# A change to a kernel

A Trainium2 kernel in Tile. Each change is traced through the code before it is run; then its result is given, and at the end why.

## The inputs

From the reference program:

~~~python
D_MODEL = 1024
BATCH = 1
SEQ = 2048
DEPTH = 1
GLA_HEADS = 4
GLA_DK = 64
GLA_DV = 128
GLA_KEY_W = GLA_HEADS * GLA_DK
GLA_VAL_W = GLA_HEADS * GLA_DV
GLA_GATE_RANK = 16
GLA_GATE_NORMALIZER = 16.0
GLA_CHUNK = 64
POOL_GROUPS = 4
POOL_WINDOWS = (2, 4, 8, 16)
POOL_W = D_MODEL // 2
POOL_GW = POOL_W // POOL_GROUPS
IN_WIDTHS = (GLA_KEY_W, GLA_KEY_W, GLA_VAL_W, GLA_VAL_W, GLA_GATE_RANK, POOL_W, D_MODEL, D_MODEL)
D_IN = sum(IN_WIDTHS)
N_GROUPS = 4
EXPERTS_PER_GROUP = 8
N_EXPERTS = N_GROUPS * EXPERTS_PER_GROUP
TOP_K_IN_GROUP = 2
D_EXPERT = 256
MOE_BLOCK = 128
NORM_EPS = 1e-6
kernel_name = "hybrid_gla_pool_hmoe_block"
_drawn_inputs = setup_inputs
def setup_inputs(seed: int = 0) -> dict:
    key = jax.random.key(seed)
    ks = jax.random.split(key, 24)
    L, D = DEPTH, D_MODEL
    nrm = lambda k, shape, s: jax.random.normal(k, shape, jnp.float32) * s
    return {
        "x": nrm(ks[0], (BATCH, SEQ, D), 1.0),
        "norm1_g": 1.0 + nrm(ks[1], (L, D), 0.05),
        "w_in": nrm(ks[2], (L, D, D_IN), D ** -0.5),
        "w_alpha_up": nrm(ks[3], (L, GLA_GATE_RANK, GLA_KEY_W), GLA_GATE_RANK ** -0.5),
        "b_alpha": nrm(ks[4], (L, GLA_KEY_W), 0.1),
        "gla_norm_g": 1.0 + nrm(ks[5], (L, GLA_VAL_W), 0.05),
        "w_gla_branch": nrm(ks[6], (L, GLA_VAL_W, D), GLA_VAL_W ** -0.5),
        "pool_w": nrm(ks[7], (L, POOL_GROUPS, POOL_GW, POOL_GW), POOL_GW ** -0.5),
        "pool_scale": 1.0 + nrm(ks[8], (L, POOL_W), 0.05),
        "w_pool_branch": nrm(ks[9], (L, POOL_W, D), POOL_W ** -0.5),
        "w_out": nrm(ks[10], (L, D, D), D ** -0.5),
        "norm2_g": 1.0 + nrm(ks[11], (L, D), 0.05),
        "w_router_group": nrm(ks[12], (L, D, N_GROUPS), D ** -0.5),
        "b_router_group": nrm(ks[13], (L, N_GROUPS), 0.01),
        "w_router_expert": nrm(ks[14], (L, N_GROUPS, D, EXPERTS_PER_GROUP), D ** -0.5),
        "b_router_expert": nrm(ks[15], (L, N_GROUPS, EXPERTS_PER_GROUP), 0.01),
        "w_exp_gate": nrm(ks[16], (L, N_EXPERTS, D, D_EXPERT), D ** -0.5),
        "w_exp_up": nrm(ks[17], (L, N_EXPERTS, D, D_EXPERT), D ** -0.5),
        "w_exp_down": nrm(ks[18], (L, N_EXPERTS, D_EXPERT, D), D_EXPERT ** -0.5),
        "norm_f_g": 1.0 + nrm(ks[19], (D,), 0.05),
    }
def setup_inputs(seed=0):
    import zlib
    import numpy as np
    out = dict(_drawn_inputs(seed))
    spreads = {}
    factors = {'b_router_group': 6.509, 'b_router_expert': 4.598}
    for name, (base, spread) in spreads.items():
        noise = np.random.default_rng([zlib.crc32(name.encode()), seed]).standard_normal(out[name].shape)
        drawn = base * np.exp(spread * noise) if base else spread * noise
        out[name] = __import__('jax').numpy.asarray(drawn.astype(out[name].dtype))
    for name, factor in factors.items():
        out[name] = (out[name] * factor).astype(out[name].dtype)
    return out
~~~

## The kernel

This version passes the check below. Parts that the changes do not touch are left out, as marked.

~~~python
from contextlib import ExitStack
import numpy as np
import concourse.bass as bass
from concourse import mybir
F32 = mybir.dt.float32
F16 = mybir.dt.float16
BF16 = mybir.dt.bfloat16
I32 = mybir.dt.int32
AF = mybir.ActivationFunctionType
OP = mybir.AluOpType
AX = mybir.AxisListType
PSUM = bass.MemoryType.PSUM
D = 1024
KT = 8
TB = 512
TT = TB // 128
NE = 32
RW = 56
CAP = 128 + RW
PW = 1024
EPS = 1e-6
WSC = 64.0
ASC = 16.0
# ... lines 24 to 40 stand in the diff
        self.pp = e(tc.tile_pool(name="pp", bufs=1, space=PSUM))
        self.mix = ExitStack()
        m = self.mix.enter_context
        self.early = ExitStack()
        self.ce = self.early.enter_context(tc.tile_pool(name="ce", bufs=1))
# ... lines 46 to 54 stand in the diff
        return self.pp.tile([128, 512], F32, name="acc", bufs=4)
    def aux(self):
        return self.pp.tile([128, 512], F32, name="aux", bufs=4)
    def auxh(self):
        return self.pp.tile([128, 1024], F16, name="auxh", tag="aux", bufs=4)
    def consts(self):
        nc, cp, A = self.nc, self.cp, self.A
        V, S, P = nc.vector, nc.scalar, nc.gpsimd
        self.g1 = self.ce.tile([128, D], F32, name="g1r")
        nc.sync.dma_start(self.g1, A["g1r"].to_broadcast([128, D]))
        V.tensor_scalar(self.g1, self.g1, ASC, None, op0=OP.mult)
        self.mhalf = cp.tile([128, 16], F32, name="mhalf")
# ... lines 67 to 69 left out
        self.ident = cp.tile([128, 128], F32, name="ident")
        V.tensor_scalar(self.ident, dif, 0.0, None, op0=OP.is_equal)
        self.identh = cp.tile([128, 128], F16, name="identh")
        V.tensor_copy(self.identh, self.ident)
    def consts2(self):
        nc, cp, A = self.nc, self.cp, self.A
        V, S, P = nc.vector, nc.scalar, nc.gpsimd
        dif = self.dif
        self.cst = cp.tile([128, 10], F32, name="cst")
        nc.sync.dma_start(self.cst, A["cst"])
        self.caus = self.ce.tile([128, 128], I32, name="caus")
        V.tensor_scalar(self.caus, dif, 0.0, None, op0=OP.is_ge)
        self.tri = self.cx.tile([128, 128], BF16, name="tri")
        V.tensor_scalar(self.tri, dif, 0.0, None, op0=OP.is_gt)
        self.onesb = cp.tile([128, 128], BF16, name="onesb")
        V.memset(self.onesb, 1.0)
        self.rmask = self.ce.tile([128, TB], BF16, name="rmask")
# ... lines 87 to 97 stand in the diff
        t1 = cp.tile([128, 16], F32, name="t1")
        P.iota(t1, pattern=[[1, 16]], base=1, channel_multiplier=0, allow_small_or_imprecise_dtypes=True)
        self.ratio = cp.tile([128, 4, 16], F32, name="ratio")
# ... lines 101 to 106 left out
        self.wau = self.ce.tile([128, 256], F32, name="wau")
        nc.sync.dma_start(self.wau, A["wau"])
        self.wa = self.small_split("wa", A["wa"], 256)
        self.pw = self.small_split("pw", A["pw"], 512)
        self.wr = self.small_split("wr", A["wr"], 288)
        self.brow = self.cx.tile([128, 36], F32, name="brow")
        nc.sync.dma_start(self.brow, A["brow"].to_broadcast([128, 36]))
        self.St = [[self.ce.tile([128, 256], F32, name=f"S{p}{i}") for i in range(2)] for p in range(2)]
# ... lines 115 to 117 left out
        self.sT = [self.ce.tile([128, 512], F32, name=f"sT{i}") for i in range(2)]
        for i in range(2):
            P.memset(self.sT[i], 0.0)
        self.halo = cp.tile([128, 4, 16], F32, name="halo")
        V.memset(self.halo, 0.0)
        self.nsc = 0
        self.route_consts()
# ... lines 125 to 173 stand in the diff
        if dma:
            for i in range(2):
                getattr(nc, self.TQ).dma_start(dst(i), hh[i], transpose=True)
            return
        for i in range(2):
            pt = self.auxh()
            for k in range(KT):
                nc.tensor.transpose(pt[:, k * 128:(k + 1) * 128], hh[i][:, k * 128:(k + 1) * 128], self.identh)
            p3 = pt.rearrange("p (k t) -> p k t", k=KT)
            if i == 0:
                nc.scalar.activation(dst(i), p3, AF.Copy)
            else:
                nc.vector.tensor_copy(dst(i), p3)
    def x_load(self, b, t):
# ... lines 188 to 201 stand in the diff
        rhs = rhs or self.hT
        n = len(rhs)
        for k in range(n):
            for i, (a, c) in enumerate(self.PASSES):
                nc.tensor.matmul(ps, w(a, k), rhs[k][:, c], start=k == 0 and i == 0, stop=k == n - 1 and i == 2)
    def chunk(self, i):
        w = self.wsplit(self.A["wm"][i])
        return lambda a, k: w[:, a, k * 128:(k + 1) * 128]
    def p1a(self):
        nc = self.nc
        hT = self.hTn
        pa = self.aux()
        seq = [(k, a, c) for k in range(KT) for a, c in self.PASSES]
        for n, (k, a, c) in enumerate(seq):
            j = n % 4
            nc.tensor.matmul(pa[32 * j:32 * j + 32, :], self.wa[a][:, k * 32:(k + 1) * 32], hT[k][:, c],
                             start=n < 4, stop=n >= len(seq) - 4, tile_position=(0, 32 * j))
        asb = self.tmp()
# ... lines 220 to 226 stand in the diff
        for p in range(2):
            z = self.aux()
            nc.tensor.matmul(z, self.wau[:, p * 128:(p + 1) * 128], asb, start=True, stop=True)
            zs.append(z)
        for p in range(2):
            z = zs[p]
            ba = self.ba[:, p:p + 1]
            e = self.tmp()
            nc.scalar.activation(e, z, AF.Abs, bias=ba)
            nc.scalar.activation(e, e, AF.Exp, scale=-1.0)
            nc.scalar.activation(e, e, AF.Ln, bias=1.0)
            la = self.tmp()
            nc.vector.tensor_scalar(la, z, ba, 0.0, op0=OP.add, op1=OP.min)
            nc.vector.tensor_tensor(la, la, e, op=OP.subtract)
# ... lines 241 to 247 stand in the diff
            s = 1.0 / 16.0
            nc.scalar.activation(E[0], d, AF.Exp, scale=s)
            nc.scalar.activation(E[1], d, AF.Exp, scale=-s)
            nc.scalar.activation(E[2], B, AF.Exp, scale=s)
            d = self.tmp()
            d3 = d.rearrange("p (s t) -> p s t", s=TT)
            nc.vector.tensor_tensor(d3, B3, B3[:, :, 127:128].to_broadcast([128, TT, 128]), op=OP.subtract)
            nc.scalar.activation(E[3], d, AF.Exp, scale=-s)
            dec = self.xe.tile([128, TT, 1], F32, name="dec", bufs=4)
            nc.vector.tensor_copy(dec, E[2].rearrange("p (s t) -> p s t", s=TT)[:, :, 127:128])
            self.E.append(E)
            self.dec.append(dec)
    def p2q(self, p):
        nc = self.nc
        E = self.E[p]
        ps = self.acc()
        self.proj(self.chunk(Q0 + p), ps)
        qs = DSC * 0.125
        nc.vector.scalar_tensor_tensor(E[0], ps, qs, E[0], op0=OP.mult, op1=OP.mult)
        nc.vector.scalar_tensor_tensor(E[2], ps, qs, E[2], op0=OP.mult, op1=OP.mult)
    def p2k(self, p):
        nc = self.nc
        E = self.E[p]
        ps = self.acc()
        self.proj(self.chunk(K0 + p), ps)
        nc.vector.scalar_tensor_tensor(E[3], ps, DSC, E[3], op0=OP.mult, op1=OP.mult)
        nc.vector.scalar_tensor_tensor(E[1], ps, DSC, E[1], op0=OP.mult, op1=OP.mult)
    def p2t(self, p):
        nc = self.nc
# ... lines 277 to 283 stand in the diff
        nc = self.nc
        for k in range(KT):
            for i, (a, c) in enumerate(self.PASSES):
                nc.tensor.matmul(ps, lhs[k][:, c, t * 128:(t + 1) * 128], w[k // 2][:, a, (k % 2) * 512:(k % 2 + 1) * 512],
                                 start=k == 0 and i == 0, stop=k == KT - 1 and i == 2)
# ... lines 289 to 305 stand in the diff
        par = self.nsc % 2
        S0 = [self.St[p][par] for p in range(2)]
        S1 = [self.St[p][1 - par] for p in range(2)]
# ... lines 309 to 311 left out
        pq = [self.aux(), self.aux()]
        for p in range(2):
            for h in range(2):
                r = slice(h * 64, (h + 1) * 64)
                nc.tensor.matmul(pq[h][:, p * 128:(p + 1) * 128], self.E[p][1][r, c], self.E[p][0][r, c], start=True,
# ... lines 317 to 327 left out
        for p in range(2):
            for h in range(2):
                r = slice(h * 64, (h + 1) * 64)
                q = slice(h * 128, (h + 1) * 128)
                nc.vector.scalar_tensor_tensor(S1[p][r, q], S0[p][r, q], self.dec[p][r, s, :],
                                               pi[r, p * 128:(p + 1) * 128], op0=OP.mult, op1=OP.add)
        return S0, sT
    def gla_b(self, s, S0, sT):
        nc = self.nc
        c = slice(s * 128, (s + 1) * 128)
        v = self.v[s]
        po = self.aux()
        for p in range(2):
            nc.tensor.matmul(po[:, p * 256:(p + 1) * 256], self.E[p][2][:, c], S0[p], start=True, stop=False)
# ... lines 342 to 365 stand in the diff
        w = 2 << g
# ... lines 367 to 373 stand in the diff
        if b == 0:
# ... lines 375 to 429 stand in the diff
        nc = self.nc
        if t == 0:
            self.L = self.x2.tile([128, TT, 36], F32, name="L", bufs=1)
        pl = self.aux()
        for k in range(KT):
            for i, (a, c) in enumerate(self.PASSES):
                nc.tensor.matmul(pl[:, :36], h2[a][:, k], self.wr[c][:, k * 36:(k + 1) * 36],
                                 start=k == 0 and i == 0, stop=k == KT - 1 and i == 2)
        nc.vector.scalar_tensor_tensor(self.L[:, t], pl[:, :36], DSC, self.brow, op0=OP.mult, op1=OP.add)
# ... lines 439 to 490 stand in the diff
        def logits(t):
            self.logits(t, h2[t])
        def mm(t, hf):
# ... lines 494 to 500 stand in the diff
            s, n = self.weights(0), self.weights(1)
            for i in (0, 1, 3, 4):
                self.split1(s, i)
# ... lines 504 to 522 stand in the diff
            logits(3)
            self.route(b, 2, 1)
            self.route(b, 3, 1)
            self.mid.close()
            self.mq = self.ctx.enter_context(self.tc.tile_pool(name="mq", bufs=1))
            self.gf = self.mq.tile([128, D], F32, name="gfr")
            self.nc.sync.dma_start(self.gf, self.A["gfr"].to_broadcast([128, D]))
# ... lines 530 to 552 stand in the diff
    def route_consts(self):
        nc, cp = self.nc, self.cp
        V, P = nc.vector, nc.gpsimd
        self.c32 = cp.tile([128, 32], F32, name="c32")
        P.iota(self.c32, pattern=[[-1, 32]], base=32, channel_multiplier=0, allow_small_or_imprecise_dtypes=True)
        self.i32 = cp.tile([128, 32], F32, name="i32")
        P.iota(self.i32, pattern=[[1, 32]], base=0, channel_multiplier=0, allow_small_or_imprecise_dtypes=True)
        self.tok1 = cp.tile([128, self.NTT], F32, name="tok1")
        P.iota(self.tok1, pattern=[[128, self.NTT]], base=1, channel_multiplier=1, allow_small_or_imprecise_dtypes=True)
        self.slot = cp.tile([128, 256], F32, name="slot")
# ... lines 563 to 585 left out
    def rt(self, shape, dt=F32):
# ... lines 587 to 593 left out
        nc.vector.tensor_reduce(m, x, axis=AX.X, op=OP.max)
        k = self.rt(shape)
        nc.vector.tensor_tensor(k, x, m.to_broadcast(shape), op=OP.is_equal)
        nc.vector.tensor_tensor(k, k, cnt[:, None, :].to_broadcast(shape), op=OP.mult)
        m2 = self.rt(shape[:2] + [1])
        nc.vector.tensor_reduce(m2, k, axis=AX.X, op=OP.max)
        oh = self.rt(shape)
        nc.vector.tensor_tensor(oh, k, m2.to_broadcast(shape), op=OP.is_equal)
        return oh, m
    def route(self, b, t0=0, TT=TT):
        nc = self.nc
        V, S = nc.vector, nc.scalar
        L = self.L[:, t0:t0 + TT]
# ... lines 607 to 618 left out
        V.tensor_tensor(ohb, oh1, oh2, op=OP.add)
# ... lines 620 to 635 left out
        V.tensor_tensor(d, gl, gm.to_broadcast([128, TT, 4]), op=OP.subtract)
        e, f = self.rt([128, TT, 4]), self.rt([128, TT, 4])
        S.activation(e, d, AF.Sigmoid)
        S.activation(f, d, AF.Sigmoid, scale=-1.0)
        V.reciprocal(f, f)
        V.tensor_tensor(e, e, f, op=OP.mult)
        pg = self.rt([128, TT, 1])
        V.tensor_reduce(pg, e, axis=AX.X, op=OP.add)
        V.reciprocal(pg, pg)
        dl = self.rt([128, TT, 1])
        V.tensor_tensor(dl, m1, m2, op=OP.subtract)
        w2 = self.rt([128, TT, 2])
        S.activation(w2[:, :, 0:1], dl, AF.Sigmoid)
        self.end = [S.activation(w2[:, :, 1:2], dl, AF.Sigmoid, scale=-1.0).ins]
        V.tensor_tensor(fld[:, :, :, 1], w2, pg.to_broadcast([128, TT, 2]), op=OP.mult)
        sg = self.rt([128, TT, 1])
        V.tensor_tensor(sg, ex[:, :, 0:1], ex[:, :, 1:2], op=OP.is_lt)
        V.tensor_scalar(sg, sg, 2.0, -1.0, op0=OP.mult, op1=OP.add)
        V.tensor_tensor(fld[:, :, 0, 0:1], self.tok1[:, tb, None], sg, op=OP.mult)
        V.tensor_scalar(fld[:, :, 1, 0:1], fld[:, :, 0, 0:1], -1.0, None, op0=OP.mult)
        for i, oh in enumerate((oh1, oh2)):
            q = self.rt([128, TT, 32])
            V.tensor_tensor(q, oh, pr3, op=OP.mult)
# ... lines 659 to 665 stand in the diff
                Ak = self.x2.tile([128, 256], F32, name="Ak", bufs=2)
                V.tensor_scalar(Ak, self.slot, rk[:, t, i:i + 1], None, op0=OP.is_equal)
                st, sp = t == 0 and i == 0, t == TT - 1 and i == 1
                nc.tensor.matmul(pm[:, :64], Ak[:, :128], Bk[:, t].rearrange("p f e -> p (f e)"), start=st, stop=sp)
                for h in range(2):
                    rhs = Bk[:, t].rearrange("p f (c h e) -> p (f c) h e", h=2, e=8)[:, :, h]
                    nc.tensor.matmul(pe[h][:64, :32], Ak[:, 128 + 64 * h:192 + 64 * h], rhs, start=st, stop=sp)
        for T, p in ((self.Tm, pm[:, :64]), (self.Tr[0], pe[0][:64, :32]), (self.Tr[1], pe[1][:64, :32])):
            T2 = T.rearrange("p f e -> p (f e)")
            V.tensor_tensor(T2, T2, p, op=OP.add)
    def tables(self):
        mp, V = self.mp, self.nc.vector
# ... lines 678 to 690 left out
        V.tensor_scalar(t, self.tab[1][3], 2.0, None, op0=OP.mult)
# ... lines 692 to 694 left out
    def spill(self):
        nc, mp = self.nc, self.mp
        V = nc.vector
        T = lambda name, sh=[32], dt=F32: mp.tile([128] + sh, dt, name="s" + name)
        pc = self.aux()
# ... lines 700 to 714 left out
        V.tensor_tensor_scan(self.ct, one, self.nt, 0.0, op0=OP.mult, op1=OP.add)
# ... lines 716 to 723 left out
        for _, _, l, _ in self.tab:
# ... lines 725 to 727 left out
        V = self.nc.vector
# ... lines 729 to 743 left out
    def moe(self):
        tc = self.tc
        self.mp = self.ctx.enter_context(tc.tile_pool(name="mp", bufs=1))
# ... lines 747 to 761 left out
        E = mybir.EngineType
# ... lines 763 to 774 left out
    DM, TQ = (False, True, True, 2), "sync"
# ... lines 776 to 781 left out
    def load(self, src, down):
        f = self.mq.tile([128, PW], F32, name="msd", bufs=self.BSD) if down else self.mw.tile([128, PW], F32, name="mst", bufs=self.BST)
        self.nc.sync.dma_start(f, src)
        return f
# ... lines 786 to 794 left out
    def split(self, s):
        for i in self.ORDER:
            self.split1(s, i)
# ... lines 798 to 807 left out
    def rows(self, s, i):
        P = s["P"]
        ii, w, l, _ = self.tab[i == 2]
        c = P // 2 + P % 2 * 8 if i == 2 else s["e"][i]
        dst, ix = (self.out.rearrange("n (h c) -> (n h) c", h=2), self.half) if i == 2 else (self.out, ii)
# ... lines 813 to 821 left out
    def mo_x(self, s, i):
        nc, mp, P, H = self.nc, self.mp, s["P"], s["H"][i]
# ... lines 824 to 826 left out
        if i < 2:
            for a in range(2):
                pt = self.auxh()
# ... lines 830 to 851 left out
    def base(self, s, i):
        P = s["P"]
# ... lines 854 to 874 left out
        for o, ps in ((0, pg), (1, pu)):
# ... lines 876 to 882 left out
    def mo_act(self, s, h):
        nc, mp = self.nc, self.mp
        pg, pu = s["ps"][h]
        sg = mp.tile([128, 2 * CAP], F32, name="sg", bufs=2)
        nc.scalar.activation(sg, pg, AF.Sigmoid, scale=DSC)
        nc.vector.scalar_tensor_tensor(sg, pg, DSC, sg, op0=OP.mult, op1=OP.mult)
# ... lines 889 to 900 left out
    def mo_out(self, s, i, x, w):
        nc = self.nc
        for hf in range(2):
# ... lines 904 to 908 left out
            xh = x[:, hf * 512:(hf + 1) * 512]
# ... lines 910 to 912 left out
        ps = self.acc()
# ... lines 914 to 920 left out
        nc.vector.scalar_tensor_tensor(x, ps, w, x, op0=OP.mult, op1=OP.add)
    def finish(self, s, i):
        nc = self.nc
        x, o, _, l, nl = s["X"][i]
# ... lines 925 to 934 left out
        P = s["P"]
# ... lines 936 to 953 left out
    def overflow(self):
        nc, tc = self.nc, self.tc
        V = nc.vector
# ... lines 957 to 960 left out
        with tc.For_i(0, n):
# ... lines 962 to 985 left out
            pt = self.aux()
# ... lines 987 to 992 left out
            ii, w, _, _ = self.columns(tb, "o", mp)
# ... lines 994 to 1003 left out
            for a in range(2):
                pt = self.auxh()
# ... lines 1006 to 1014 left out
            V.tensor_scalar(self.it, self.it, 1.0, None, op0=OP.add)
        n = nc.values_load(self.tot[0:1, 1:2], min_val=0, max_val=nt, skip_runtime_bounds_check_because="0 or all tiles")
        with tc.For_i(0, n) as t:
            x = self.mxs[0]
            rows = self.out[bass.ds(t * 128, 128)]
            nc.sync.dma_start(x, rows)
            y, r = self.rstd(x)
            V.scalar_tensor_tensor(y, x, r, self.gf, op0=OP.mult, op1=OP.mult)
            nc.sync.dma_start(rows, y)
def hybrid(tc, A, out, NTOK=2048, cap=CAP, dbg=None):
    nc = tc.nc
# ... lines 1026 to 1036 stand in the diff
        tail = []
        for b in range(m.NB):
            tail = m.block(b, tail)
        m.mix.close()
        m.moe()
def layout(i):
    f = lambda a: np.asarray(a)
    w_in = f(i["w_in"])[0]
    def chan(w):
# ... lines 1046 to 1055 stand in the diff
    up = np.concatenate([up, np.zeros_like(up)] * 4, axis=0)
    col = lambda x: x.reshape(-1, 128).T
    wr = np.concatenate([f(i["w_router_group"])[0], f(i["w_router_expert"])[0].transpose(1, 0, 2).reshape(D, 32)], axis=1)
    we = np.concatenate([f(i["w_exp_gate"])[0].reshape(NE, 8, 128, 256).transpose(0, 2, 1, 3).reshape(NE, 128, 2048),
                         f(i["w_exp_up"])[0].reshape(NE, 8, 128, 256).transpose(0, 2, 1, 3).reshape(NE, 128, 2048),
                         f(i["w_exp_down"])[0].reshape(NE, 2, 128, 1024).transpose(0, 2, 1, 3).reshape(NE, 128, 2048)],
# ... lines 1062 to 1069 stand in the diff
        "wr": wr.reshape(8, 128, 36).transpose(1, 0, 2).reshape(128, 288),
        "brow": np.concatenate([f(i["b_router_group"])[0].ravel(), f(i["b_router_expert"])[0].ravel()])[None],
        "cst": np.concatenate([col(f(i["gla_norm_g"])[0]), col(f(i["pool_scale"])[0]),
                               col(f(i["b_alpha"])[0])], axis=1),
# ... lines 1074 to 1078 left out
    return {k: np.ascontiguousarray(v) for k, v in A.items()}
# ... lines 1080 to 1091 left out
~~~

## The check

Each version is built for the chip and then run in the instruction-level simulator with its race detector on. The run must end, and the outputs must be finite and agree with the reference within bounds. A version can fail by a data race, a semaphore race, a deadlock, NaN or inf, wrong values, a read of memory that it has not written, or a refusal by the build. The simulator fills memory that was never written with NaN and refuses most reads of bytes that still belong to an earlier tile. Tile gives a tile its slot at its first write; tiles of one tag take their slots in the order in which the code first writes them, while other ready work may be reordered; a deadlock over slots is found when the kernel is built. The race detector takes semaphore waits and drains, with what follows from them, as order. Queue order serves between TensorE's matmuls and transposes, except in the row-tile case below; on another engine it does not order a compute instruction's write after an earlier compute instruction's read, whatever the distance. It also counts as data races, when nothing orders them, two engines on one PSUM bank and 32-partition quadrant, reads included; two matmuls from different row tiles of one tiling mode into one bank and quadrant; and two Pool instructions in which different Q7 cores both read or both write the same 16 partitions, the cores being counted from each operand's start partition. A wait on an engine's compute instruction covers its earlier compute instructions. Most reads of SBUF or PSUM bytes last written under another tensor's name are refused, padding included.

## Change 1, to the kernel above

~~~diff
--- before.py
+++ after.py
@@ -24,17 +24,18 @@
 DSC = 1.0 / (WSC * ASC)
 BIG = 1.0e30
 OOB = 16384.0
-Q0, K0, U0, GG0, GP0, BR0, NCH = 0, 2, 4, 8, 16, 24, 32
-V0, R0, O0, NMV = 0, 4, 8, 16
+Q0, K0, U0 = 0, 2, 4
+V0, R0, GG0, GP0, O0, BG0, BP0 = 0, 4, 8, 16, 24, 32, 36
 class Mixer:
     def __init__(self, ctx, tc, A, NTOK, cap, out):
         self.ctx, self.tc, self.nc, self.A = ctx, tc, tc.nc, A
         self.NTOK, self.NB, self.cap, self.out = NTOK, NTOK // TB, cap, out
         self.NTT = NTOK // 128
         self.pools()
-        self.xl = [self.x_load(0, 0)]
+        self.xl = {0: self.x_load(0, 0)}
         self.consts()
-        self.xl += [self.x_load(0, t) for t in range(1, TT)]
+        for t in (2, 1, 3):
+            self.xl[t] = self.x_load(0, t)
     def pools(self):
         tc, e = self.tc, self.ctx.enter_context
         self.cp = e(tc.tile_pool(name="cp", bufs=1))
@@ -46,9 +47,7 @@
         self.xe = self.early.enter_context(tc.tile_pool(name="xe", bufs=1))
         self.cx = m(tc.tile_pool(name="cx", bufs=1, side="right"))
         self.x2 = m(tc.tile_pool(name="x2", bufs=1, side="right"))
-        self.xp = m(tc.tile_pool(name="xp", bufs=1, side="right"))
         self.mid = ExitStack()
-        self.vr = self.mid.enter_context(tc.tile_pool(name="vr", bufs=1, side="right"))
         self.wp = self.mid.enter_context(tc.tile_pool(name="wp", bufs=1, side="right"))
         self.H = tc.dram_tile([self.NTOK, 2, D], F16, name="h2d")
     def acc(self):
@@ -87,11 +86,12 @@
         V.memset(self.rmask, 1.0)
         for s in range(TT):
             V.memset(self.rmask[:, s * 128:s * 128 + 1], 0.0)
-        self.gg = cp.tile([128, 4], F32, name="gg")
-        V.tensor_scalar(self.gg, self.cst[:, 0:4], ASC, None, op0=OP.mult)
         self.ps = cp.tile([128, 4], F32, name="ps")
         V.tensor_scalar(self.ps, self.cst[:, 4:8], DSC * ASC, None, op0=OP.mult)
         self.ba = self.cst[:, 8:10]
+        self.ggr = self.ce.tile([128, 512], F32, name="ggr")
+        nc.sync.dma_start(self.ggr, A["ggr"].to_broadcast([128, 512]))
+        V.tensor_scalar(self.ggr, self.ggr, ASC, None, op0=OP.mult)
         self.g2 = self.cx.tile([128, D], F32, name="g2r")
         nc.sync.dma_start(self.g2, A["g2r"].to_broadcast([128, D]))
         V.tensor_scalar(self.g2, self.g2, ASC, None, op0=OP.mult)
@@ -125,49 +125,53 @@
     def small_split(self, name, src, n):
         nc = self.nc
         cx = self.cx if name == "wr" else self.ce
-        f = self.wp.tile([128, 1024], F32, name="wst", bufs=3)
+        f = self.wp.tile([128, 1024], F32, name="wst", bufs=self.NST)
         nc.sync.dma_start(f[:, :n], src)
         h = cx.tile([128, n], F16, name=name + "h")
         l = cx.tile([128, n], F16, name=name + "l")
         nc.scalar.activation(h, f[:, :n], AF.Copy, scale=WSC)
         nc.vector.scalar_tensor_tensor(l, f[:, :n], WSC, h, op0=OP.mult, op1=OP.subtract)
         return h, l
+    def stage(self, src):
+        f = self.wp.tile([128, 1024], F32, name="wst", bufs=self.NST)
+        self.nc.sync.dma_start(f, src)
+        return f
     def wsplit(self, src):
-        nc = self.nc
-        f = self.wp.tile([128, 1024], F32, name="wst", bufs=3)
-        nc.sync.dma_start(f, src)
-        w = self.wp.tile([128, 2, 1024], F16, name="wh", bufs=9)
+        return self.halves(self.stage(src))
+    def halves(self, f):
+        nc = self.nc
+        w = self.wp.tile([128, 2, 1024], F16, name="wh", bufs=self.NWH)
         nc.scalar.activation(w[:, 0], f, AF.Copy, scale=WSC)
         nc.vector.scalar_tensor_tensor(w[:, 1], f, WSC, w[:, 0], op0=OP.mult, op1=OP.subtract)
         return w
-    def tmp(self):
-        return self.x2.tile([128, TB], F32, name="tmp", bufs=5)
+    def et(self, shape=(128, TB), dt=F32):
+        return self.xe.tile(list(shape), dt, name="et", bufs=self.NET)
+    def bt(self, shape=(128, TB), dt=F32):
+        return self.x2.tile(list(shape), dt, name="bt", bufs=self.NBT)
+    tmp = bt
+    NST, NWH, NET, NBT = 6, 7, 18, 16
     def rms(self, ss, n, cnt):
         nc = self.nc
         r = self.x2.tile([128, 16], F32, name="rms", bufs=6)
         nc.vector.tensor_scalar(r[:, :n], ss, 1.0 / cnt, EPS, op0=OP.mult, op1=OP.add)
         nc.gpsimd.tensor_tensor(r[:, :n], r[:, :n], self.mhalf[:, :n], op=OP.pow)
         return r
-    def transposed_pair(self, dst, src_tiles, cols, gain):
-        nc = self.nc
-        pt = self.aux()
-        for i, x in enumerate(src_tiles):
-            nc.tensor.transpose(pt[:, i * 128:(i + 1) * 128], x[:, cols], self.ident)
-        nc.scalar.activation(dst[:, 0], pt, AF.Copy, scale=gain)
-        nc.vector.scalar_tensor_tensor(dst[:, 1], pt, gain, dst[:, 0], op0=OP.mult, op1=OP.subtract)
     def normed(self, x, g, store=None, quick=False):
         nc = self.nc
-        j = self.x2.tile([128, D], F16, name="junk", tag="tmp", bufs=5)
+        j = self.bt([128, D], F16)
         s = self.x2.tile([128, 1], F32, name="nss", bufs=4)
         nc.scalar.activation(j, x, AF.Square, accum_out=s)
         r = self.rms(s, 1, D)
         nc.vector.scalar_tensor_tensor(x, x, r[:, 0:1], g, op0=OP.mult, op1=OP.mult)
-        hh = [self.x2.tile([128, D], F16, name="hh", bufs=5) for _ in range(2)]
-        nc.scalar.activation(hh[0], x, AF.Copy)
-        (nc.vector if quick else nc.gpsimd).tensor_tensor(hh[1], x, hh[0], op=OP.subtract)
+        hh = self.hilo(x, nc.vector if quick else nc.gpsimd)
         if store is not None:
             for i in range(2):
                 nc.gpsimd.dma_start(store[:, i, :], hh[i])
+        return hh
+    def hilo(self, x, eng):
+        hh = [self.bt([128, D], F16) for _ in range(2)]
+        self.nc.scalar.activation(hh[0], x, AF.Copy)
+        eng.tensor_tensor(hh[1], x, hh[0], op=OP.subtract)
         return hh
     def turn(self, hh, dst, dma):
         nc = self.nc
@@ -188,14 +192,95 @@
         x = self.x2.tile([128, D], F32, name="x", bufs=4)
         self.nc.sync.dma_start(x, self.A["x"][b * TB + t * 128:b * TB + (t + 1) * 128, :])
         return x
-    def p0_norm(self, b, t):
-        return self.normed(self.xl[t] if b == 0 else self.x_load(b, t), self.g1)
-    def p0_turn(self, t, hh, dma=True):
-        if t == 0:
+    def p0_norm(self, b, i, eng=None):
+        xs = [self.xl[t] if b == 0 else self.x_load(b, t) for t in (i, i + 2)]
+        hh = [self.normed(x, self.g1) for x in xs]
+        x0, x2 = xs
+        n = D // 2
+        e = self.nc.gpsimd if eng is None else eng
+        e.tensor_tensor(x2[:, n:], x2[:, :n], x2[:, n:], op=OP.add)
+        e.tensor_tensor(x2[:, :n], x0[:, :n], x2[:, :n], op=OP.subtract)
+        e.tensor_tensor(x0[:, :n], x2[:, n:], x0[:, :n], op=OP.subtract)
+        e.tensor_tensor(x0[:, n:], x0[:, n:], x0[:, :n], op=OP.subtract)
+        return hh + [self.hilo(x, self.nc.vector) for x in xs]
+    def p0_turn(self, i, hh, dma=True):
+        if i == 0:
             H = self.xe.tile([128, 2, KT, TB], F16, name="hT", bufs=1)
-            self.hTn, self.Hn = [H[:, :, k, :] for k in range(KT)], H
-        H = self.Hn
-        self.turn(hh, lambda i: H[:, i, :, t * 128:(t + 1) * 128], dma)
+            HS = self.xe.tile([128, 2, 2, 2, KT, 128], F16, name="hS", bufs=1)
+            self.hTn, self.Hn, self.HSn = [H[:, :, k, :] for k in range(KT)], H, HS
+        H, HS = self.Hn, self.HSn
+        for j, t in enumerate((i, i + 2)):
+            self.turn(hh[j], lambda a: H[:, a, :, t * 128:(t + 1) * 128], dma)
+        for j in range(2):
+            self.turn(hh[2 + j], lambda a: HS[:, i, j, a], True)
+    def sevens(self, H, HS):
+        raw = lambda t2, k2: lambda i, a, k: H[:, a, k2 * 4 + k, (2 * t2 + i) * 128:(2 * t2 + i + 1) * 128]
+        sm = lambda j, k2: lambda i, a, k: HS[:, i, j, a, k2 * 4 + k]
+        return {"A11": raw(0, 0), "A12": raw(0, 1), "A22": raw(1, 1), "S2": sm(0, 0), "S4": sm(0, 1), "S3": sm(1, 0), "S1": sm(1, 1)}
+    def seven(self, L, n1, n2, new, post, fill=()):
+        nc = self.nc
+        I = range(2)
+        fill = list(fill)
+        def product(name, w, ps, start=True, stop=True):
+            if fill:
+                fill.pop(0)()
+            for i in I:
+                for k in range(4):
+                    for m, (a, c) in enumerate(self.PASSES):
+                        nc.tensor.matmul(ps[i], L[name](i, c, k), w[k // 2][:, a, (k % 2) * 512:(k % 2 + 1) * 512],
+                                         start=start and k == 0 and m == 0, stop=stop and k == 3 and m == 2)
+        def load(n, k2):
+            return [self.stage(self.A["wv"][n + 2 * k2 + j]) for j in I]
+        def split(f):
+            return [self.halves(x) for x in f]
+        def less(out, x, y):
+            for o, p, q in zip(out, x, y):
+                self.LE(nc).tensor_tensor(o, p, q, op=OP.subtract)
+        def add(o, ps, x):
+            for i in I:
+                nc.vector.scalar_tensor_tensor(o[i], ps[i], DSC, x[i], op0=OP.mult, op1=OP.add)
+        c11, c12, c21, c22 = ([None] * 2 for _ in range(4))
+        b11 = load(n1, 0)
+        p = [self.aux() for _ in I]
+        product("A11", split(b11), p)
+        for i in I:
+            c11[i] = new()
+            nc.scalar.activation(c11[i], p[i], AF.Copy, scale=DSC)
+        b12 = load(n2, 0)
+        less(b11, b12, b11)
+        q = [self.acc() for _ in I]
+        product("S1", split(b11), q, stop=False)
+        for i in I:
+            c22[i] = new()
+        add(c22, q, c11)
+        b22 = load(n2, 1)
+        less(b12, b22, b12)
+        s = [self.acc() for _ in I]
+        product("S3", split(b12), s, stop=False)
+        add(c22, s, c22)
+        product("S4", split(b22), q, start=False)
+        less(b22, b22, b11)
+        p = [self.aux() for _ in I]
+        product("S2", split(b22), p)
+        for i in I:
+            c21[i], c12[i] = new(), new()
+        add(c21, p, c11)
+        add(c22, p, c22)
+        add(c12, q, c21)
+        for i in I:
+            post(i, 1, c12[i])
+            post(i + 2, 1, c22[i])
+        b21 = load(n1, 1)
+        p = [self.aux() for _ in I]
+        product("A12", split(b21), p)
+        add(c11, p, c11)
+        less(b21, b21, b22)
+        product("A22", split(b21), s, start=False)
+        add(c21, s, c21)
+        for i in I:
+            post(i, 0, c11[i])
+            post(i + 2, 0, c21[i])
+    LE = staticmethod(lambda nc: nc.gpsimd)
     PASSES = ((0, 0), (0, 1), (1, 0))
     def proj(self, w, ps, rhs=None):
         nc = self.nc
@@ -220,7 +305,7 @@
         nc.scalar.activation(asb, pa, AF.Copy, scale=DSC)
         self.asb = asb
     def p1b(self):
-        nc, xp = self.nc, self.xp
+        nc = self.nc
         asb = self.asb
         self.E, self.dec = [], []
         zs = []
@@ -241,7 +326,7 @@
             B = self.tmp()
             nc.vector.tensor_tensor_scan(B, self.rmask, la, 0.0, op0=OP.mult, op1=OP.add)
             B3 = B.rearrange("p (s t) -> p s t", s=TT)
-            E = [self.xe.tile([128, TB], F32, name="E", bufs=8) for _ in range(4)]
+            E = [self.et() for _ in range(4)]
             d = self.tmp()
             d3 = d.rearrange("p (s t) -> p s t", s=TT)
             nc.vector.tensor_tensor(d3, B3, B3[:, :, 63:64].to_broadcast([128, TT, 128]), op=OP.subtract)
@@ -277,7 +362,7 @@
         pt = self.aux()
         for s in range(TT):
             nc.tensor.transpose(pt[:, s * 128:(s + 1) * 128], self.E[p][3][:, s * 128:(s + 1) * 128], self.ident)
-        ke = self.xe.tile([128, TB], F32, name="kend", bufs=2)
+        ke = self.et()
         nc.scalar.activation(ke, pt, AF.Copy)
         self.kend[p] = ke
     def tokmajor(self, lhs, w, t, ps):
@@ -289,17 +374,25 @@
     def p3v(self, t, w):
         ps = self.acc()
         self.tokmajor(self.hT, w, t, ps)
-        v = self.vr.tile([128, 512], F32, name="v", tag="vr", bufs=8)
+        v = self.v[t] = self.et()
         self.nc.scalar.activation(v, ps, AF.Copy, scale=DSC)
-        self.v.append(v)
     def p3r(self, t, w):
-        nc = self.nc
         ps = self.acc()
         self.tokmajor(self.hT, w, t, ps)
-        r = self.vr.tile([128, 512], F32, name="r", tag="vr", bufs=8)
-        nc.scalar.activation(r, ps, AF.Sigmoid, scale=DSC)
-        nc.vector.scalar_tensor_tensor(r, ps, DSC, r, op0=OP.mult, op1=OP.mult)
-        self.rs.append(r)
+        r = self.rs[t] = self.et()
+        self.nc.scalar.activation(r, ps, AF.Sigmoid, scale=DSC)
+        self.nc.vector.scalar_tensor_tensor(r, ps, DSC, r, op0=OP.mult, op1=OP.mult)
+    def p3(self, fill):
+        nc = self.nc
+        def post(t, n, x):
+            if n == 0:
+                self.v[t] = x
+                return
+            g = self.tmp()
+            nc.scalar.activation(g, x, AF.Sigmoid)
+            nc.gpsimd.tensor_tensor(x, x, g, op=OP.mult)
+            self.rs[t] = x
+        self.seven(self.L7, V0, R0, self.et, post, fill)
     def gla_a(self, s):
         nc = self.nc
         c = slice(s * 128, (s + 1) * 128)
@@ -342,24 +435,30 @@
             for h in (2 * p, 2 * p + 1):
                 nc.tensor.matmul(po[:, h * 128:(h + 1) * 128], sT[:, h * 128:(h + 1) * 128],
                                  v[:, h * 128:(h + 1) * 128], start=False, stop=h % 2 == 1)
-        j = self.x2.tile([128, 512], F16, name="junk2", tag="tmp", bufs=5)
+        j = self.tmp([128, 512], F16)
         ss = self.xe.tile([128, 4], F32, name="oss", bufs=3)
         for h in range(4):
             nc.scalar.activation(j[:, h * 128:(h + 1) * 128], po[:, h * 128:(h + 1) * 128], AF.Square,
                                  accum_out=ss[:, h:h + 1])
-        nc.vector.tensor_tensor(self.rs[s], self.rs[s], po, op=OP.mult)
+        o = self.rs[s]
+        nc.vector.tensor_tensor(o, o, po, op=OP.mult)
         r = self.rms(ss, 4, 128)
-        o3 = self.rs[s].rearrange("p (h c) -> p h c", h=4)
-        nc.vector.tensor_tensor(o3, o3, r[:, :4, None].to_broadcast([128, 4, 128]), op=OP.mult)
-    def gla_t(self, h):
-        o = self.xp.tile([128, 2, TB], F16, name="om", bufs=8)
-        self.transposed_pair(o, self.rs, slice(h * 128, (h + 1) * 128), self.gg[:, h:h + 1])
-        self.oT.append(o)
+        for h in range(4):
+            n = slice(h * 128, (h + 1) * 128)
+            nc.vector.scalar_tensor_tensor(o[:, n], o[:, n], r[:, h:h + 1], self.ggr[:, n], op0=OP.mult, op1=OP.mult)
+        self.oT.append(self.turned(o))
+    def turned(self, x):
+        nc = self.nc
+        hl, o = self.bt([128, 2, 512], F16), self.bt([128, 8, 128], F16)
+        nc.scalar.activation(hl[:, 0], x, AF.Copy)
+        nc.gpsimd.tensor_tensor(hl[:, 1], x, hl[:, 0], op=OP.subtract)
+        getattr(nc, self.TQ).dma_start(o, hl.rearrange("p a c -> p (a c)"), transpose=True)
+        return o
     def pool_u(self, b, g):
-        nc, xp = self.nc, self.xp
+        nc = self.nc
         ps = self.acc()
         self.proj(self.chunk(U0 + g), ps)
-        u = self.xe.tile([128, 16 + TB], F32, name="u", bufs=2)
+        u = self.et([128, 16 + TB])
         nc.vector.tensor_copy(u[:, 0:16], self.halo[:, g])
         nc.scalar.activation(u[:, 16:], ps, AF.Copy, scale=DSC)
         nc.vector.tensor_copy(self.halo[:, g], u[:, TB:])
@@ -367,7 +466,7 @@
         a, sh, lo = u, 1, 17 - w
         while sh < w:
             lo += sh
-            n = self.xe.tile([128, 16 + TB], F32, name="us", bufs=2)
+            n = self.et([128, 16 + TB])
             nc.gpsimd.tensor_tensor(n[:, lo:], a[:, lo:], a[:, lo - sh:16 + TB - sh], op=OP.add)
             a, sh = n, sh * 2
         assert lo == 16
@@ -375,55 +474,59 @@
             nc.vector.tensor_tensor(a[:, 16:32], a[:, 16:32], self.ratio[:, g], op=OP.mult)
         pd = self.tmp()
         nc.vector.scalar_tensor_tensor(pd, a[:, 16:], 1.0 / w, u[:, 16:], op0=OP.mult, op1=OP.subtract)
-        pc = self.x2.tile([128, 2, TB], F16, name="pc", bufs=1)
+        pc = self.bt([128, 2, TB], F16)
         nc.scalar.activation(pc[:, 0], pd, AF.Copy, scale=ASC)
         nc.vector.scalar_tensor_tensor(pc[:, 1], pd, ASC, pc[:, 0], op0=OP.mult, op1=OP.subtract)
         return pc
     def pool_w(self, g, pc):
-        nc, xp = self.nc, self.xp
+        nc = self.nc
         ps = self.aux()
         self.proj(lambda a, k: self.pw[a][:, g * 128:(g + 1) * 128], ps, [pc])
-        m = xp.tile([128, 2, TB], F16, name="om", bufs=8)
+        m = self.bt([128, 2, TB], F16)
         sc = self.ps[:, g:g + 1]
         nc.scalar.activation(m[:, 0], ps, AF.Copy, scale=sc)
         nc.vector.scalar_tensor_tensor(m[:, 1], ps, sc, m[:, 0], op0=OP.mult, op1=OP.subtract)
         self.mixT.append(m)
-    def gate(self, j):
-        nc, xp = self.nc, self.xp
-        s1, s2 = self.tmp(), self.tmp()
-        for s, c0 in ((s2, GP0), (s1, GG0)):
-            ps = self.acc()
-            self.proj(self.chunk(c0 + j), ps)
-            nc.scalar.activation(s, ps, AF.Sigmoid, scale=DSC)
-        return s1, s2
-    def gate_y(self, j, s1, s2):
-        nc, xp = self.nc, self.xp
-        w = self.chunk(BR0 + j)
-        yp = self.acc()
-        self.proj(lambda a, k: w(a, k + 4), yp, self.mixT)
-        nc.vector.scalar_tensor_tensor(s2, yp, DSC * ASC, s2, op0=OP.mult, op1=OP.mult)
-        yg = self.acc()
-        self.proj(w, yg, self.oT)
-        nc.vector.scalar_tensor_tensor(s1, yg, DSC * ASC, s1, op0=OP.mult, op1=OP.mult)
-        nc.gpsimd.tensor_tensor(s1, s1, s2, op=OP.add)
-        m = self.vr.tile([128, 2, TB], F16, name="mT", tag="vr", bufs=KT)
-        nc.scalar.activation(m[:, 0], s1, AF.Copy)
-        nc.gpsimd.tensor_tensor(m[:, 1], s1, m[:, 0], op=OP.subtract)
-        self.mT.append(m)
+    def gates(self, c):
+        s = {}
+        def post(t, n, x):
+            self.nc.scalar.activation(x, x, AF.Sigmoid)
+            s[t, n] = x
+        self.seven(self.L7, GG0 + 4 * c, GP0 + 4 * c, self.et, post)
+        return s
+    def merge(self, c, s):
+        nc = self.nc
+        for n, w0 in ((1, BP0), (0, BG0)):
+            w = [self.wsplit(self.A["wv"][w0 + 2 * c + j]) for j in range(2)]
+            for t in range(TT):
+                ps = self.acc()
+                for k in range(4):
+                    for i, (a, b) in enumerate(self.PASSES):
+                        lhs = self.oT[t][:, 4 * b + k] if n == 0 else self.mixT[k][:, b, t * 128:(t + 1) * 128]
+                        nc.tensor.matmul(ps, lhs, w[k // 2][:, a, (k % 2) * 512:(k % 2 + 1) * 512],
+                                         start=k == 0 and i == 0, stop=k == 3 and i == 2)
+                x = s[t, n]
+                nc.vector.scalar_tensor_tensor(x, ps, DSC * ASC, x, op0=OP.mult, op1=OP.mult)
+                if n == 0:
+                    nc.gpsimd.tensor_tensor(x, x, s[t, 1], op=OP.add)
+                    self.mT[t].append(self.turned(x))
     def out_mm(self, b, t, hf, w):
         nc = self.nc
         if hf == 0:
-            self.xo = self.x_load(b, t)
+            self.xo[t] = self.x_load(b, t)
         ps = self.acc()
-        self.tokmajor(self.mT, w[hf], t, ps)
-        xh = self.xo[:, hf * 512:(hf + 1) * 512]
+        for k in range(KT):
+            for i, (a, c) in enumerate(self.PASSES):
+                nc.tensor.matmul(ps, self.mT[t][k // 4][:, 4 * c + k % 4], w[k // 2][:, a, (k % 2) * 512:(k % 2 + 1) * 512],
+                                 start=k == 0 and i == 0, stop=k == KT - 1 and i == 2)
+        xh = self.xo[t][:, hf * 512:(hf + 1) * 512]
         nc.vector.scalar_tensor_tensor(xh, ps, DSC, xh, op0=OP.mult, op1=OP.add)
     def out_norm(self, b, t, quick=False):
         rows = slice(b * TB + t * 128, b * TB + (t + 1) * 128)
-        self.nc.gpsimd.dma_start(self.out[rows, :], self.xo)
-        return self.normed(self.xo, self.g2, self.H[rows], quick)
+        self.nc.gpsimd.dma_start(self.out[rows, :], self.xo[t])
+        return self.normed(self.xo[t], self.g2, self.H[rows], quick)
     def out_turn(self, hh, dma):
-        h2 = [self.xp.tile([128, KT, 128], F16, name="h2T", tag="om", bufs=8) for _ in range(2)]
+        h2 = [self.bt([128, KT, 128], F16) for _ in range(2)]
         self.turn(hh, lambda i: h2[i], dma)
         return h2
     def logits(self, t, h2):
@@ -439,52 +542,42 @@
     def block(self, b, tail):
         last = b + 1 == self.NB
         tail = tail + [lambda: None] * (4 - len(tail))
-        self.hT = self.hTn
+        self.hT, self.L7 = self.hTn, self.sevens(self.Hn, self.HSn)
         self.kend = [None, None]
-        self.rs, self.oT, self.mixT, self.mT = [], [], [], []
+        self.oT, self.mixT, self.mT, self.xo = [], [], [[] for _ in range(TT)], {}
         if b:
-            self.v = []
+            self.v, self.rs = {}, {}
+            self.p3([lambda: None] + tail)
         self.p2q(0)
-        tail[0]()
         self.p2k(0)
-        tail[1]()
         self.p2q(1)
         self.p2t(0)
-        tail[2]()
         self.p2k(1)
-        tail[3]()
-        if b:
-            wv = [self.wsplit(self.A["wv"][V0 + j]) for j in range(4)]
-            self.p3v(0, wv)
+        if b == 0:
+            wr = [self.wsplit(self.A["wv"][R0 + j]) for j in range(4)]
+            self.p3r(0, wr)
             self.p2t(1)
             for t in range(1, TT):
-                self.p3v(t, wv)
-        wr = [self.wsplit(self.A["wv"][R0 + j]) for j in range(4)]
-        if b == 0:
-            self.p3r(0, wr)
+                self.p3r(t, wr)
+        else:
             self.p2t(1)
+        pc = None
         for t in range(TT):
             g = self.gla_a(t)
-            if t or b:
-                self.p3r(t, wr)
+            pn = self.pool_u(b, t)
+            if t:
+                self.pool_w(t - 1, pc)
+            pc = pn
             self.gla_b(t, *g)
-        pc = self.pool_u(b, 0)
-        for g in range(1, 4):
-            pn = self.pool_u(b, g)
-            self.pool_w(g - 1, pc)
-            self.gla_t(g - 1)
-            pc = pn
-        self.gla_t(3)
+        sg = self.gates(0)
+        self.pool_w(3, pc)
+        self.merge(0, sg)
+        sg = self.gates(1)
+        self.merge(1, sg)
         nx = {}
-        for j in range(KT):
-            if j == KT - 2 and not last:
-                for t in range(2):
-                    nx[t] = self.p0_norm(b + 1, t)
-            sg = self.gate(j)
-            if j == 0:
-                self.pool_w(3, pc)
-            self.gate_y(j, *sg)
-        wo = [[self.wsplit(self.A["wv"][O0 + 4 * hf + j]) for j in range(4)] for hf in range(2)]
+        if not last:
+            nx[0] = self.p0_norm(b + 1, 0)
+            self.p0_turn(0, nx[0], self.DM[1])
         hh, h2 = {}, {}
         def turn(t):
             h2[t] = self.out_turn(hh[t], self.DM[2] and not (last and t >= self.DM[3]))
@@ -494,7 +587,9 @@
             self.out_mm(b, t, hf, wo)
             if hf:
                 hh[t] = self.out_norm(b, t, last and t >= self.QT)
+        wo = [self.wsplit(self.A["wv"][O0 + j]) for j in range(4)]
         mm(0, 0)
+        mm(1, 0)
         if last:
             self.early.close()
             self.mw = self.ctx.enter_context(self.tc.tile_pool(name="mw", bufs=1))
@@ -504,19 +599,20 @@
             for i in (0, 1, 3, 4):
                 self.fetch(n, i)
             self.first = [s, n]
+        mm(2, 0)
+        mm(3, 0)
+        wo = [self.wsplit(self.A["wv"][O0 + 4 + j]) for j in range(4)]
+        if last:
             mm(0, 1)
-            mm(1, 0)
             mm(1, 1)
             turn(0)
-            mm(2, 0)
+            mm(2, 1)
             logits(0)
             self.route(b, 0, 1)
-            mm(2, 1)
             turn(1)
-            mm(3, 0)
+            mm(3, 1)
             logits(1)
             self.route(b, 1, 1)
-            mm(3, 1)
             turn(2)
             logits(2)
             turn(3)
@@ -530,23 +626,16 @@
             for i in (2, 5):
                 self.fetch(s, i)
             return None
+        nx[1] = self.p0_norm(b + 1, 1)
+        self.p0_turn(1, nx[1], self.DM[1])
         mm(0, 1)
-        for t in range(2):
-            self.p0_turn(t, nx[t], self.DM[1])
-        for t in range(2, 4):
-            nx[t] = self.p0_norm(b + 1, t)
-        mm(1, 0)
         mm(1, 1)
-        for t in range(2, 4):
-            self.p0_turn(t, nx[t], self.DM[1])
         self.p1a()
         turn(0)
-        mm(2, 0)
         mm(2, 1)
         self.p1b()
         turn(1)
         logits(0)
-        mm(3, 0)
         mm(3, 1)
         logits(1)
         return [lambda: turn(2), lambda: (logits(2), turn(3)), lambda: logits(3), lambda: self.route(b)]
@@ -659,7 +748,7 @@
             V.tensor_reduce(rk[:, :, i:i + 1], q, axis=AX.X, op=OP.add)
         pm, pe = self.aux(), [self.aux(), self.aux()]
         for i, oh in enumerate((oh1, oh2)):
-            Bk = self.x2.tile([128, TT, 2, 32], F32, name="Bk", tag="tmp", bufs=5)
+            Bk = self.bt([128, TT, 2, 32])
             for f in range(2):
                 V.tensor_tensor(Bk[:, :, f], oh, fld[:, :, i, f:f + 1].to_broadcast([128, TT, 32]), op=OP.mult)
             for t in range(TT):
@@ -1026,11 +1115,12 @@
     with ExitStack() as ctx:
         m = Mixer(ctx, tc, A, NTOK, cap, out)
         wv = [m.wsplit(A["wv"][V0 + j]) for j in range(4)]
-        m.v = []
-        for t in range(TT):
-            m.p0_turn(t, m.p0_norm(0, t), m.DM[0])
+        m.v, m.rs = {}, {}
+        for i in range(2):
+            m.p0_turn(i, m.p0_norm(0, i, nc.vector), m.DM[0])
             m.hT = m.hTn
-            m.p3v(t, wv)
+            for t in (i, i + 2):
+                m.p3v(t, wv)
         m.consts2()
         m.p1a()
         m.p1b()
@@ -1046,10 +1136,11 @@
         k, n = w.shape[0] // 128, w.shape[1] // 128
         return np.ascontiguousarray(w.reshape(k, 128, n, 128).transpose(2, 1, 0, 3).reshape(n, 128, k * 128))
     def mov(w):
-        return w.reshape(4, 2, 128, 512).transpose(0, 2, 1, 3).reshape(4, 128, 1024)
+        return w.reshape(-1, 2, 128, 512).transpose(0, 2, 1, 3).reshape(-1, 128, 1024)
+    def cols(w):
+        return [mov(w[:, c:c + 512]) for c in range(0, w.shape[1], 512)]
     o = np.cumsum([0, 256, 256, 512, 512, 16, 512, 1024, 1024])
     q, k, v, r, a, u, gg, gp = (w_in[:, o[n]:o[n + 1]] for n in range(8))
-    br = np.concatenate([chan(f(i["w_gla_branch"])[0]), chan(f(i["w_pool_branch"])[0])], axis=2)
     wo = f(i["w_out"])[0]
     wa = np.concatenate([a, np.zeros_like(a)], axis=1)
     up = f(i["w_alpha_up"])[0]
@@ -1062,8 +1153,10 @@
                         axis=2)
     A = {
         "x": f(i["x"])[0],
-        "wm": np.concatenate([chan(q), chan(k), chan(u), chan(gg), chan(gp), br]),
-        "wv": np.concatenate([mov(v), mov(r), mov(wo[:, :512]), mov(wo[:, 512:])]),
+        "wm": np.concatenate([chan(q), chan(k), chan(u)]),
+        "wv": np.concatenate(cols(v) + cols(r) + cols(gg) + cols(gp) + cols(wo) + cols(f(i["w_gla_branch"])[0])
+                             + cols(f(i["w_pool_branch"])[0])),
+        "ggr": f(i["gla_norm_g"])[0][None],
         "wa": wa.reshape(8, 128, 32).transpose(1, 0, 2).reshape(128, 256),
         "wau": up,
         "pw": f(i["pool_w"])[0].transpose(1, 0, 2).reshape(128, 512),
~~~

### Trace

1. Hunks in order.
- Constants: weight chunk indices are renumbered; gates and branches move from `wm` to `wv`.
- `__init__`: x tiles 0, 2, 1, 3 go into a dict.
- Pools: `xp` and `vr` go.
- `consts2`: `gg` becomes a row `ggr` in `ce`.
- Staging: `stage`/`halves`, with `wst` 6 and `wh` 7.
- Tags: `et` (18, in `xe`) and `bt` (16, in `x2`) replace `E`, `kend`, `u`, `us`, `tmp`, `hh`, `pc`, `om` and `vr`.
- `normed`/`hilo`: scratch and halves come from `bt`.
- `p0_norm`/`p0_turn`: token tiles go in pairs (i, i+2), with sums in `hS`.
- `seven`: seven half-size products, PSUM `aux`/`acc`.
- `p3v`, `p3r`, `p3`: results in `et`.
- `gla_b`, `turned`: per-tile transposes by DMA.
- `pool_u`, `pool_w`: tags only.
- `gates`, `merge`: token-major.
- `out_mm`: `self.xo` is now a dict over t.
- `block`: new order, with all four `mm(t, 0)` before any `mm(t, 1)`.
- `route`: `Bk` in `bt`.
- `hybrid`, `layout`: start-up pairs and new weight tables.

2. Is the algebra of `seven` right? `p0_norm` makes x2[n:] = A21+A22 (S1), x2[:n] = A11−A21 (S3), x0[:n] = S1−A11 (S2), x0[n:] = A12−S2 (S4). `sevens` maps S2 and S4 to j=0 and S3 and S1 to j=1, which matches `HS[:, i, j, a]`. Weights: b11 becomes B12−B11, b12 becomes B22−B12, b22 becomes B22−b11, b21 becomes B21−b22. c22 = P1+P5+P7+P6; c12 = P5+P3+P1+P6; c21 = P1+P6+P7 plus A22 times the negated T4; c11 = P1+P2. All four quadrants are right.

3. Are the open groups in `q` and `s` safe? Each tile is one 2 KiB bank. `q` is started by S1, read, then continued by S4 with `start=False`. Only that tile uses the bank, so no other `first_mm` clears its bits, and the Trainium skill's PSUM page allows a synchronised read in mid-group. `q` and `s` take all 4 `acc`; the fills in `p3` use `aux` (`logits` one, `route` four). `product` runs its fill before the first write of `p`, so those slots come free in order.

4. Table indices. `cols` gives v 0..3, r 4..7, gg 8..15, gp 16..23, wo 24..31, gla branch 32..35, pool branch 36..39. `GG0 + 4*c`, `BG0 + 2c + j` and `O0 + 4 + j` (28..31) agree with that.

5. `wst` and `wh`. `seven` holds b11, b12, b22 = 6 `wst`; b21 comes after the last read of b11 in `less(b22, b22, b11)`. `wh`: two per product. The second `wo` (4) follows `mm(3, 0)`, the last use of the first four. No stall that cannot end.

6. `et`, 18 slots. Block 0: v 4 + E 8 = 12; `ke` replaces E[3] for each p, leaving 6 E + 2 kend; with r 4 that is 16. `pool_u(0)` adds u and one n: 18, exactly full. At t=1, v[0] and rs[0] are done: 14, plus u, n, n = 17. Block 1: 8 E + 8 from `seven` = 16, then 17 at `ke`, and again 18 in `pool_u(0)`. It fits.

7. Space. Old known sum of the changed pools against the new one:
- `xe`: 45,536 to about 71,008.
- `ce`: 17,920 to 19,968.
- `x2`: known part 42,048 to 52,288.
- `xp` and `vr`: minus 32,768.
- `wp`: 49,152 to 53,248.
Growth is about 9,088 bytes, to about 202,176 with `cx`, before `cp` and the `rt` tiles. The sizes of `rt` and the tables are left out, so the total cannot be formed.

8. Tag `x`, 4 slots: `x = self.x2.tile([128, D], F32, name="x", bufs=4)` is unchanged. At start-up tiles 0, 2, 1, 3 fill the four and each is finished by its `hilo`. Block 0 then runs `nx[0] = self.p0_norm(b + 1, 0)`: two x tiles, both last read there.

9. Same tag in the out projection. `mm(0, 0)`, `mm(1, 0)`, `mm(2, 0)`, `mm(3, 0)` each run `self.xo[t] = self.x_load(b, t)`. Each is needed again in `mm(t, 1)` and `out_norm`. So all 4 slots are held. The next code, when the block is not the last, is `nx[1] = self.p0_norm(b + 1, 1)`, which loads x tiles b+1/1 and b+1/3: a fifth and a sixth. Before the change `self.xo` was one tile, finished before the next t.

10. Can the scheduler step round this by running `mm(0, 1)` first? Its matmuls and its add into `xo[0]` do not need the fifth x, so they may go ahead. `xo[0]` is released only after `out_norm(b, 0)`, whose `normed` has `nc.scalar.activation(j, x, AF.Square, accum_out=s)` with j from `bt`, and `hilo` with two more `bt` tiles. In code order, the `bt` tile j of `p0_norm(b + 1, 1)` is first written earlier, by the Square that reads the fifth x. Tiles of one tag are first written in code order, so j of `normed(xo[0])` must wait for that Square. `nss` and `rms` impose the same order.

11. The chain closes: fifth x waits for a release of one of `xo[0..3]`; each release waits for its `normed`; that waits in `bt` order for j of `p0_norm(b + 1, 1)`; that reads the fifth x. Free `bt` slots do not help, since the order is what binds. With NTOK 2048 and TB 512, NB = 4, so block 0 already meets it.

12. Do left-out lines change this? Lines 494 to 500 stand in the diff, whose context has `self.out_mm(b, t, hf, wo)` and `if hf:` with `out_norm`. The load sits in `out_mm`, which is printed whole.

13. Remaining places. `turned` writes [128, 1024] F16 by DMA transpose into SBUF from the `TQ` queue: 2-byte, 128 partitions, legal, and one stream. `merge` reads `oT[t][:, 4*b+k]`, hi 0..3 and lo 4..7, correct. In the last block `early.close()` comes after the last `et` use.

14. Weighing: the algebra, indices and the `et` count hold; space is open but the growth is moderate. The `x` tag needs five tiles with four slots on every schedule that keeps tag order, in block 0. The forecast is that the build finds a deadlock over slots.

Verdict before the run: it deadlocks (chance of passing: 6 in 100).

### Result

The version deadlocked.

~~~text
DeadlockException: Deadlock detected!
Tile x_2275 (needed by I-2276, InstDMACopy from kernel.py::193) is waiting for a slot of tag 'x' (without tag= or offset=, a tile's tag is its name) of pool 'x2' (bufs=4); all of that tag's slots are held by x_2143, x_2171, x_2199, x_2227.
Tile wh_2778 (needed by I-2779, InstActivation from kernel.py::144) is waiting for a slot of tag 'wh' (without tag= or offset=, a tile's tag is its name) of pool 'wp' (bufs=7); all of that tag's slots are held by wh_2625, wh_2628, wh_2667, wh_2670, wh_2713, wh_2716, wh_2775.
Tile wst_3119 (needed by I-3120, InstDMACopy from kernel.py::137) is waiting for a slot of tag 'wst' (without tag= or offset=, a tile's tag is its name) of pool 'wp' (bufs=6); all of that tag's slots are held by wst_2621, wst_2705, wst_2707, wst_3014, wst_3016, wst_3087.
If the tiles on a line above must be live at the same time, raise bufs= for their tag or give some of them another tag.
  line 1181, in kernel: with _tile.TileContext(nc, schedule_with_timeline_sim=True) as tc:
~~~

## Trying a fix

Steps 9 to 11 found it: x_2143, x_2171, x_2199 and x_2227 are `xo[0..3]`, and x_2275 is the fifth x of `p0_norm(b + 1, 1)`. wh_2778 and wst_3119 wait downstream, in the next block. The load must follow two `out_norm` calls.

~~~diff
--- before.py
+++ after.py
@@ -627,8 +627,8 @@
                 self.fetch(s, i)
             return None
+        mm(0, 1)
+        mm(1, 1)
         nx[1] = self.p0_norm(b + 1, 1)
         self.p0_turn(1, nx[1], self.DM[1])
-        mm(0, 1)
-        mm(1, 1)
         self.p1a()
         turn(0)
~~~

`out_norm` of tiles 0 and 1 now comes first in `bt` order and frees two x slots, so the pair makes exactly four. The `bt` count peaks at 16 of 16: four of `mT`, four of `hh`, eight halves of the pair, which `p0_turn` then frees. `p1a` still follows the completed `hT`. No bytes are added. What may remain hidden is a space overrun, a race or wrong values behind the deadlock. Chance of passing: 66 in 100.

The patched version stopped with an error in the simulator.

~~~text
RuntimeError: Attempt to read from psum tensor acc_1250 but that data is in the middle of an accumulation group. 
~~~

### A second try, on top of the first

The run shows the first fault gone: the kernel built, and a second fault that the deadlock hid now shows. The simulator refuses a read of acc_1250 inside an accumulation group. In `seven`, `product("S1", split(b11), q, stop=False)` leaves `q` open, and `add(c22, q, c11)` reads it before S4 closes it. `s` has the same slip: S3 leaves it open, `add(c22, s, c22)` reads it, and only A22 closes it. Step 3 took the hardware's allowance for the simulator's. These are the only printed products read while open. The repair here is to close each group before its read and keep every sum. Merely setting stop early would reopen a closed group with `start=False`. Each product therefore gets its own complete group, and the vector adds carry the sums that PSUM carried.

~~~diff
--- before.py
+++ after.py
@@ -250,22 +250,26 @@
         less(b11, b12, b11)
         q = [self.acc() for _ in I]
-        product("S1", split(b11), q, stop=False)
+        product("S1", split(b11), q)
         for i in I:
-            c22[i] = new()
-        add(c22, q, c11)
+            c12[i] = new()
+        add(c12, q, c11)
         b22 = load(n2, 1)
         less(b12, b22, b12)
         s = [self.acc() for _ in I]
-        product("S3", split(b12), s, stop=False)
-        add(c22, s, c22)
-        product("S4", split(b22), q, start=False)
+        product("S3", split(b12), s)
+        for i in I:
+            c22[i] = new()
+        add(c22, s, c12)
+        product("S4", split(b22), q)
+        add(c12, q, c12)
         less(b22, b22, b11)
         p = [self.aux() for _ in I]
         product("S2", split(b22), p)
         for i in I:
-            c21[i], c12[i] = new(), new()
+            c21[i] = new()
         add(c21, p, c11)
         add(c22, p, c22)
-        add(c12, q, c21)
+        add(c12, p, c12)
+        add(c21, s, c21)
         for i in I:
             post(i, 1, c12[i])
@@ -276,5 +280,5 @@
         add(c11, p, c11)
         less(b21, b21, b22)
-        product("A22", split(b21), s, start=False)
+        product("A22", split(b21), s)
         add(c21, s, c21)
         for i in I:
~~~

Every product now starts and stops its own group, so no read falls inside one. The sums stay: c12 = P1+P5+S4+S2, c22 = P1+P5+S3+S2, c21 = P1+S2+S3+A22, c11 unchanged. Eight `et` tiles and four `acc` tiles remain as before, and S4 and A22 overwrite `q` and `s` only after their reads. Open risks are a race in the new transposes or wrong values, which neither run has reached. Chance of passing: 71 in 100.

The patched version passed the check.

The passing run confirms both repairs together; it was not run on a chip. The patch cures the slot cycle and the simulator's refusal. It gives up carrying S4 and A22 on open PSUM groups, adds four vector instructions per `seven`, and places the next pair's norm after `mm(1, 1)`.

"The load must follow two `out_norm` calls" is too strong: loading the pair before `mm(0, 0)` would also avoid five live tiles. "Which neither run has reached" is false of the transposes: S1 reads `hS`, filled by DMA transposes.

## Why change 1 failed

Slots: by the check's rule a tag's tiles are first written in code order, so a release that itself needs a new tile of another tag cannot overtake that tag's earlier tiles. Before the change one `self.xo` was normed before the next was loaded, so the load of the next block never met four held tiles.

Groups: for matmuls issued as they are here, the simulator refuses a read of PSUM whose accumulation group has not been closed by `stop`. The Trainium skill's PSUM page allows a synchronised read of a partial sum, so for this second fault only the checker objects, and the patch cures it for the check. The old projections closed each group before it was read.

On a chip. The build stops while the instructions are being ordered, so no program exists and nothing reaches a chip.

The trace in hindsight. The forecast was right, and by the true cause; steps 9 to 11 decided it and hold.

Step 3 is right about the hardware but not about the check: its mid-group reads were the second fault, which the deadlock hid. Step 14 did not list them as a risk.

Step 6: "then 17 at `ke`" is false. `ke` is first written from `pt`, after the transposes have read `E[p][3]`, so the need stays at 16, in line with the step's own "`ke` replaces E[3]". The 18 at `pool_u(0)` holds.

Step 7's sums recount exactly for 71,008, 52,288 and 9,088 bytes; its 202,176 leaves out the 512 bytes of `dif` in `cx`, with which it is 202,688. It rightly left the total open over unprinted tiles. The patched version enlarges no pool, so its pass shows that they fit.

To carry over. When a reordering keeps several tiles of one tag alive across later code, count them together with every load of that tag before their release, and check whether the releasing instructions write another tag (here `bt`) whose earlier tiles depend on the waiting load. Judge a read of an open PSUM group by the check's rule as well as the hardware's.
